# A change to a kernel

A Trainium2 kernel in Tile for eight cores. Each change is traced through the code before it is run; then its result is given, and at the end why.

## The inputs

From the reference program:

~~~python
D_MODEL = 1024
BATCH = 1
SEQ = 1024
DEPTH = 2
MEM_LEN = 256
EPS = 1e-6
Q_BLOCK = 128
A_HEADS = 8
A_QK_DIM = 64
A_V_DIM = 2 * A_QK_DIM
A_WIDTH = A_HEADS * A_V_DIM
B_WIDTH = D_MODEL // 2
CONV_W = 3
C_HEADS = 12
C_DIM = 128
C_WIDTH = C_HEADS * C_DIM
X_HEADS = 4
X_DIM = 128
X_WIDTH = X_HEADS * X_DIM
EVEN_MIX = A_WIDTH + B_WIDTH + X_WIDTH
ODD_MIX = C_WIDTH + X_WIDTH
EVEN_IN = 4 * A_WIDTH + 4 * B_WIDTH + 2 * X_WIDTH
ODD_IN = 4 * C_WIDTH + C_HEADS + 2 * X_WIDTH
kernel_name = "hybrid_diffattn_shortconv_fox_memxattn"
_drawn_inputs = setup_float32
def setup_float32(seed: int = 0) -> dict:
    key = jax.random.key(0)
    ks = jax.random.split(key, 32)
    it = iter(range(32))
    ne = (DEPTH + 1) // 2
    no = DEPTH // 2
    def nrm(shape, scale):
        return scale * jax.random.normal(ks[next(it)], shape, jnp.float32)
    def gain(shape):
        return 1.0 + 0.02 * jax.random.normal(ks[next(it)], shape, jnp.float32)
    return {
        "x": nrm((BATCH, SEQ, D_MODEL), 1.0),
        "mem": nrm((BATCH, MEM_LEN, D_MODEL), 1.0),
        "e_norm_g": gain((ne, D_MODEL)),
        "e_w_in": nrm((ne, D_MODEL, EVEN_IN), D_MODEL ** -0.5),
        "e_w_out": nrm((ne, EVEN_MIX, D_MODEL), EVEN_MIX ** -0.5),
        "e_a_q_norm_g": gain((ne, A_QK_DIM)),
        "e_a_k_norm_g": gain((ne, A_QK_DIM)),
        "e_a_lambda": nrm((ne, 4, A_QK_DIM), 0.1),
        "e_a_out_norm_g": gain((ne, A_V_DIM)),
        "e_b_conv_w": nrm((ne, CONV_W, B_WIDTH), CONV_W ** -0.5),
        "e_b_conv_b": nrm((ne, B_WIDTH), 0.02),
        "e_x_q_norm_g": gain((ne, X_DIM)),
        "e_x_k_norm_g": gain((ne, X_DIM)),
        "e_mem_norm_g": gain((ne, D_MODEL)),
        "e_w_mem_kv": nrm((ne, D_MODEL, 2 * X_WIDTH), D_MODEL ** -0.5),
        "o_norm_g": gain((no, D_MODEL)),
        "o_w_in": nrm((no, D_MODEL, ODD_IN), D_MODEL ** -0.5),
        "o_w_out": nrm((no, ODD_MIX, D_MODEL), ODD_MIX ** -0.5),
        "o_c_q_norm_g": gain((no, C_DIM)),
        "o_c_k_norm_g": gain((no, C_DIM)),
        "o_c_forget_b": 3.0 + nrm((no, C_HEADS), 0.5),
        "o_x_q_norm_g": gain((no, X_DIM)),
        "o_x_k_norm_g": gain((no, X_DIM)),
        "o_mem_norm_g": gain((no, D_MODEL)),
        "o_w_mem_kv": nrm((no, D_MODEL, 2 * X_WIDTH), D_MODEL ** -0.5),
    }
def setup_float32(seed=0):
    import zlib
    import numpy as np
    out = dict(_drawn_inputs(seed))
    spreads = {}
    factors = {'e_norm_g': 3.353,
     'e_a_q_norm_g': 8.0,
     'e_a_k_norm_g': 8.0,
     'e_a_out_norm_g': 8.0,
     'e_b_conv_b': 8.0,
     'e_x_q_norm_g': 8.0,
     'e_x_k_norm_g': 8.0,
     'e_mem_norm_g': 8.0,
     'o_norm_g': 8.0,
     'o_c_q_norm_g': 8.0,
     'o_c_k_norm_g': 8.0,
     'o_x_q_norm_g': 8.0,
     'o_x_k_norm_g': 8.0,
     'o_mem_norm_g': 8.0}
    for name, (base, spread) in spreads.items():
        noise = np.random.default_rng([zlib.crc32(name.encode()), seed]).standard_normal(out[name].shape)
        drawn = base * np.exp(spread * noise) if base else spread * noise
        out[name] = __import__('jax').numpy.asarray(drawn.astype(out[name].dtype))
    for name, factor in factors.items():
        out[name] = (out[name] * factor).astype(out[name].dtype)
    return out
def setup_inputs():
    return {k: jnp.asarray(v).astype(jnp.bfloat16) for k, v in setup_float32(0).items()}
~~~

## The kernel

This version passes the check below. Parts that the changes do not touch are left out, as marked.

~~~python
import bisect
import contextlib
import math
import concourse.bass as bass
from concourse import mybir
F32 = mybir.dt.float32
F16 = mybir.dt.float16
BF16 = mybir.dt.bfloat16
ALU = mybir.AluOpType
ACT = mybir.ActivationFunctionType
AX = mybir.AxisListType
GROUPS = [list(range(8))]
EPS = 1e-6
BIG = 1.0e30
def bc(ap, axis, n):
    a = ap.unsqueeze(axis)
    shape = list(a.shape)
    shape[axis] = n
    return a.broadcast_to(shape)
# ... lines 20 to 22 left out
class Plan:
# ... lines 24 to 30 left out
        self.slots = {}
    DEPTH = {"p": 2, "t": 2, "s": 4}
    def slot(self, tag, name):
# ... lines 34 to 43 left out
    def cells(self, ap):
        dims = list(ap.ap)
        ps, off = max(1, dims[0][0]), ap.offset
        if not isinstance(off, int):
# ... lines 48 to 55 left out
    def note(self, kind, name, args, kw):
        out = kw.get("out", args[0] if args else None)
        if out is None or not hasattr(out, "ap"):
# ... lines 59 to 61 left out
        ops = [a for a in ops if hasattr(a, "ap") and hasattr(a, "tensor")]
# ... lines 63 to 68 left out
        if kind == "P":
            d = max(0.04, n * (0.000513 if self.free["P"] > 28 else 0.00083))
# ... lines 71 to 73 left out
        elif kind == "V":
# ... lines 75 to 77 left out
            else:
                d = 0.065 + n * (0.00052 if half and "copy" in name else 0.00104)
# ... lines 80 to 133 left out
    def add(self, prio, gen, keys=(), kind=""):
        self.gens.append([prio, gen, self.end if self.gens else 0.0, list(keys), kind])
    def run(self):
        while self.gens:
            now = self.free["P"]
            best = None
            for q in self.gens:
                if any(k not in self.done for k in q[3]):
# ... lines 142 to 148 stand in the diff
            if best is None:
                raise ValueError([(q[0], [k for k in q[3] if k not in self.done]) for q in self.gens])
            q = best[1]
            self.free["P"] = max(now, best[2]) if best[2] < 1e9 else now
            self.end = best[2]
            try:
                with self.tc.high_priority() if q[1].gi_code.co_name.startswith("exch") else contextlib.nullcontext():
                    r = next(q[1])
            except StopIteration:
                self.gens.remove(q)
                continue
            LOG.append((best[2], self.free["P"], self.end, q[1].gi_code.co_name, q[0]))
            q[2] = self.end
            q[4], q[3] = (r[0], r[1:]) if isinstance(r, tuple) else (r or "", ())
# ... lines 163 to 172 left out
def kernel(tc, ins, outs):
# ... lines 174 to 182 left out
    v, s, g, pe = (Eng(plan, e, k) for e, k in ((nc.vector, "V"), (nc.scalar, "A"), (nc.gpsimd, "G"), (nc.tensor, "P")))
# ... lines 184 to 186 left out
    with contextlib.ExitStack() as st:
        cp = st.enter_context(tc.sbuf_pool(name="cp", bufs=1))
        wp = st.enter_context(tc.sbuf_pool(name="wp", bufs=1))
        w2 = st.enter_context(tc.sbuf_pool(name="w2", bufs=2))
        w3 = st.enter_context(tc.sbuf_pool(name="w3", bufs=3))
        pS = st.enter_context(tc.psum_pool(name="pS", bufs=4))
        pP = st.enter_context(tc.psum_pool(name="pP", bufs=2))
        pT = st.enter_context(tc.psum_pool(name="pT", bufs=2))
        def big(n):
            r = []
            for c in range(0, n, 512):
                t_ = pS.tile([128, 512], F32, name="big")
                plan.slot("s", t_[:].tensor.name)
# ... lines 200 to 203 left out
        def prj(dt=F32):
            t_ = pP.tile([128, 1024 if dt != F32 else 512], dt, name="prj")
            plan.slot("p", t_[:].tensor.name)
            return t_
        def tps(dt=F16):
            t_ = pT.tile([128, 1024 if dt != F32 else 512], dt, name="tps")
            plan.slot("t", t_[:].tensor.name)
            return t_
        def colload(dst, src, off, k0=0, k1=8):
            sync.dma_start(out=dst, in_=src[128 * k0:128 * k1, bass.ds(off, 128)].rearrange("(k p) c -> p k c", p=128))
        xt, memt = [None] * 8, [None] * 2
        W0c = wp.tile([128, 8, 1024], F16, name="W0c", tag="W0c")
        W0 = W0c[:, :, 0:512]
        Wc = W0c[:, :, 512:1024].rearrange("p k (b c) -> p k b c", b=4)
        Wx = wp.tile([128, 8, 256], F16, name="Wx", tag="Wx")
        Wm = [wp.tile([128, 8, 256], F16, name="Wm0", tag="Wm"), None]
        WO0 = wp.tile([128, 16, 1024], BF16, name="WO0", tag="WO")
        xs = wp.tile([128, 1024], BF16, name="xs")
        XT = wp.tile([128, 6, 1024], BF16, name="XT", tag="W1")
        W1_ = [None]
        n_x = [0]
        W1s = wp.tile([128, 8, 512], BF16, name="W1s")
        Wf = wp.tile([128, 8, 12], BF16, name="Wf")
# ... lines 227 to 230 left out
        def loadx(t):
            xt[t] = xtile(f"xt{t}")
            sync.dma_start(out=xt[t], in_=x[0, 128 * t:128 * (t + 1), :])
            plan.landed("x", t)
# ... lines 235 to 240 left out
        for i_, (nm, key) in enumerate((("ge", "e_norm_g"), ("gme", "e_mem_norm_g"), ("gmo", "o_mem_norm_g"), ("go", "o_norm_g"))):
# ... lines 242 to 247 left out
        for i_, (nm, key) in enumerate((("exq", "e_x_q_norm_g"), ("exk", "e_x_k_norm_g"), ("ocq", "o_c_q_norm_g"),
# ... lines 249 to 258 left out
        small.append(lambda: sync.dma_start(out=fb[:], in_=ins["o_c_forget_b"][0].partition_broadcast(128)))
        def some(n):
            for _ in range(n):
                if small:
                    small.pop(0)()
        v.memset(prow[:], 0.0)
        grow = cp.tile([8, 128], BF16, name="grow")
        loadx(0)
        sync.dma_start(out=grow[:], in_=ins["e_norm_g"][0].rearrange("(k p) -> k p", p=128))
# ... lines 268 to 276 stand in the diff
        for t in range(2):
            memt[t] = xtile(f"memt{t}")
            sync.dma_start(out=memt[t], in_=mem[0, 128 * t:128 * (t + 1), :])
            plan.landed("m", t)
        loadx(3)
        for b in range(2):
            colload(Wm[0][:, :, 128 * b:128 * (b + 1)].bitcast(BF16), ins["e_w_mem_kv"][0], pair_s * 128 + 512 * b)
            some(4)
        plan.landed("Wm", 0)
        some(99)
        plan.landed("prow")
        def loader():
            loadx(4)
# ... lines 290 to 293 left out
            loadx(5)
# ... lines 295 to 298 left out
            loadx(6)
            loadx(7)
# ... lines 301 to 310 left out
            plan.landed("ldo")
# ... lines 312 to 315 left out
        def load_W1(src):
            nc_off = [hA, hA + 1536, hB + 1536, hA + 3072, hB + 3072, hA + 4608]
            W1 = W1_[0] = wp.tile([128, 8, 768], BF16, name="W1", tag="W1")
# ... lines 319 to 321 left out
            for i, off in enumerate(nc_off):
                gate(W1[0:1, 0, 128 * i:128 * i + 1], src)
                colload(W1[:, :, 128 * i:128 * (i + 1)], wi1, off)
            plan.landed("W1")
        def load_W1s(src):
            for i, off in enumerate([hB, pair_s * 128 + 6156, hB + 4608, pair_s * 128 + 6668]):
                gate(W1s[0:1, 0, 128 * i:128 * i + 1], src)
                colload(W1s[:, :, 128 * i:128 * (i + 1)], wi1, off)
            plan.landed("W1s")
            Wm[1] = wp.tile([128, 8, 256], F16, name="Wm1", tag="Wm")
# ... lines 332 to 336 left out
        ones16 = cp.tile([128, 128], F16, name="ones16")
        g.memset(ones16[:], 1.0)
        id16 = cp.tile([128, 128], F16, name="id16")
        g.affine_select(out=id16[:], in_=ones16[:], compare_op=ALU.is_equal, fill=0.0, base=0,
                        pattern=[[-1, 128]], channel_multiplier=1)
        idb = cp.tile([128, 128], BF16, name="idb")
        g.tensor_copy(out=idb[:], in_=id16[:])
        nhalf = cp.tile([128, 8], F32, name="nhalf")
        g.memset(nhalf[:], -0.5)
        def rstd(dst, src, n):
            w_ = dst.shape[1]
            g.tensor_scalar(out=dst, in0=src, scalar1=1.0 / n, scalar2=EPS, op0=ALU.mult, op1=ALU.add)
            g.tensor_tensor(out=dst, in0=dst, in1=nhalf[:, 0:w_] if dst.shape[0] == 128 else nhalf[0:dst.shape[0], 0:w_], op=ALU.pow)
        uT = [wp.tile([128, 8, 514], BF16, name=f"uT{h}", tag=f"uT{h}") for h in range(2)]
        K0 = wp.tile([128, 1024], F16, name="K0")
        QKVZ = [wp.tile([128, 512], F16, name=f"qkvz{t}") for t in range(8)]
        Q0 = [[wp.tile([128, 128], F16, name=f"Q0{j}_{b}") for b in range(3)] for j in range(2)]
# ... lines 354 to 357 left out
        def rms_tok(src, dst):
            jk = w2.tile([128, 1024], BF16, name="sqj", tag="junk", bufs=1)
            ss = w3.tile([128, 1], F32, name="ss")
            s.activation(out=jk[:], in_=src, func=ACT.Square, accum_out=ss[:])
            rstd(dst, ss[:], 1024)
        v.memset(uT[0][:, :, 0:2], 0.0)
        zb = cp.tile([128, 256], BF16, name="zb")
        g.memset(zb[:], 0.0)
        cmask = cp.tile([128, 128], BF16, name="cmask")
        g.affine_select(out=cmask[:], in_=zb[:, 0:128], compare_op=ALU.is_ge, fill=BIG, base=0,
# ... lines 368 to 373 left out
        AL = wp.tile([128, 1024], F32, name="AL", tag="AL")
        g.iota(AL[:], pattern=[[1, 1024]], base=-896, channel_multiplier=0, allow_small_or_imprecise_dtypes=True)
        v.tensor_scalar(out=AL[:], in0=AL[:], scalar1=slope[:], scalar2=-1.0, op0=ALU.mult, op1=ALU.mult)
# ... lines 377 to 383 left out
        P = {}
        pcol = cp.tile([128, 64], F32, name="pcol")
        ge, gme, gmo, go = (pcol[:, 8 * i_:8 * i_ + 8] for i_ in range(4))
        def pcols(a):
            tp = tps(BF16)
            if a == 0:
                pe.transpose(tp[:, 0:8], grow[:], idb[0:8, 0:8])
                v.tensor_copy(out=pcol[:, 0:8], in_=tp[:, 0:8])
            elif a == 1:
                pe.transpose(tp[:, 0:2], qrow[:], idb[0:2, 0:2])
                v.tensor_copy(out=pcol[:, 32:34], in_=tp[:, 0:2])
            else:
                pe.transpose(tp[:, 0:64], prow[:], idb[0:64, 0:64])
                v.tensor_copy(out=pcol[:, 8:32], in_=tp[:, 8:32])
                v.tensor_copy(out=pcol[:, 34:64], in_=tp[:, 34:64])
        def prod(name, a, b, c):
            t_ = cp.tile([128, 1], F32, name=name)
            v.tensor_scalar(out=t_[:], in0=pcol[:, prows[a]:prows[a] + 1], scalar1=pcol[:, prows[b]:prows[b] + 1], scalar2=c,
                            op0=ALU.mult, op1=ALU.mult)
            return t_
        def params():
            P["gA0"] = prod("gA0", "aqg", "akg", -0.125)
# ... lines 406 to 412 left out
        def params1():
            goutf = cp.tile([128, 128], F32, name="goutf")
            v.tensor_scalar(out=goutf[:], in0=gout[:], scalar1=(1.0 - lam_init) * 0.5, scalar2=None, op0=ALU.mult)
            P["goutf"] = goutf
            lp = cp.tile([128, 2, 64], F32, name="lp")
            lam4 = lamr[:].rearrange("p (a d) -> p a d", a=4)
            v.tensor_tensor(out=lp[:], in0=lam4[:, 0:4:2, :], in1=lam4[:, 1:4:2, :], op=ALU.mult)
            ls = cp.tile([128, 2], F32, name="ls")
            v.tensor_reduce(out=ls[:], in_=lp[:], axis=AX.X, op=ALU.add)
# ... lines 422 to 427 left out
        def params2():
            P["gX0"] = prod("gX0", "exq", "exk", 128 ** -0.5)
            P["gC1"] = prod("gC1", "ocq", "ock", -(128 ** -0.5))
            P["gX1"] = prod("gX1", "oxq", "oxk", 128 ** -0.5)
            P["cwf"], P["cbf"] = pcol[:, 40:43], pcol[:, 43:44]
            xsT = wp.tile([128, 8, 128], BF16, name="xsT")
            P["xsT"] = xsT
        def resid():
            tp = tps(BF16)
            for k in range(8):
                pe.transpose(tp[:, 128 * k:128 * (k + 1)], xs[:, 128 * k:128 * (k + 1)], idb[:])
            v.tensor_copy(out=P["xsT"][:], in_=tp[:].rearrange("p (k q) -> p k q", k=8))
        def consts1():
            smask2 = cp.tile([128, 2, 256], BF16, name="smask2")
            for p_ in range(2):
                g.affine_select(out=smask2[:, p_, :], in_=zb[:], compare_op=ALU.is_ge, fill=BIG,
# ... lines 444 to 450 left out
            P["onesb"], P["idf"] = onesb, idf
# ... lines 452 to 456 left out
            P["smask"], P["onesf"], P["tri"] = smask, onesf, tri
        def fold(W, gk, k, eng):
# ... lines 459 to 461 left out
            else:
                eng.tensor_scalar(out=wk, in0=wk.bitcast(BF16), scalar1=gk[:, k:k + 1], scalar2=None, op0=ALU.mult)
        mT = wp.tile([128, 8, 256], BF16, name="mT")
        mkT = [wp.tile([128, 256], F16, name=f"mkT{l}") for l in range(2)]
        mv = [wp.tile([128, 2, 128], F16, name=f"mv{l}") for l in range(2)]
        def mem_norm(t):
            rms_tok(memt[t], rsm[:, t:t + 1])
            g.tensor_scalar(out=rsm5[:, t:t + 1], in0=rsm[:, t:t + 1], scalar1=0.5, scalar2=None, op0=ALU.mult)
            tp = prj(BF16)
            for k in range(8):
                pe.transpose(tp[:, 128 * k:128 * (k + 1)], memt[t][:, 128 * k:128 * (k + 1)], idb[:])
# ... lines 473 to 475 left out
        def mem_kv(l):
# ... lines 477 to 479 left out
            ps = prj()
            pr = ps[:].rearrange("p (t c) -> p t c", t=2)
            for t in range(2):
                for k in range(8):
                    pe.matmul(pr[:, t, :], lhsT=mT[:, k, 128 * t:128 * (t + 1)], rhs=Wm[l][:, k, :],
                              start=(k == 0), stop=(k == 7))
            ksq = w2.tile([128, 2, 128], F32, name="ksq", tag="qsq", bufs=1)
            kss = w3.tile([128, 2], F32, name="kss")
            for t in range(2):
                s.activation(out=mv[l][:, t, :], in_=pr[:, t, 128:256], func=ACT.Copy, scale=rsm5[:, t:t + 1])
                s.activation(out=ksq[:, t, :], in_=pr[:, t, 0:128], func=ACT.Square, scale=rsm[:, t:t + 1], accum_out=kss[:, t:t + 1])
            rstd(kss[:], kss[:], 128)
            g.tensor_tensor(out=kss[:], in0=kss[:], in1=rsm[:], op=ALU.mult)
            kn = w2.tile([128, 2, 128], F16, name="kn")
            v.tensor_tensor(out=kn[:], in0=pr[:, :, 0:128], in1=bc(kss[:], 2, 128), op=ALU.mult)
            yield "t"
            tp = tps()
# ... lines 497 to 500 left out
        def silu2(src, n, name, bufs=2, scale=0.5):
            th = w2.tile([128, n], F32, name="th" + name, bufs=bufs)
            s.activation(out=th[:], in_=src, func=ACT.Tanh, scale=scale)
            z = w3.tile([128, n], F32, name="z" + name, bufs=1 if name == "c" else 3 if name in "dx" else 2)
            v.scalar_tensor_tensor(out=z[:], in0=th[:], scalar=1.0, in1=src, op0=ALU.add, op1=ALU.mult)
            return z
        def softmax_rows(S, bias, name):
            nm = None
            for b, c0, c1 in S:
                nm0, nm = nm, w3.tile([128, 1], F32, name="nm" + name, bufs=4)
                v.tensor_tensor_reduce(out=b, in0=b, in1=bias[:, c0:c1], scale=1.0, scalar=nm0[:] if nm0 else 3.0e38,
                                       op0=ALU.add, op1=ALU.min, accum_out=nm[:])
            Pt = w2.tile([128, 1024], F16, name="P" + name)
            l = w3.tile([128, 2], F32, name="l" + name)
            for i, (b, c0, c1) in enumerate(S):
                s.activation(out=Pt[:, c0:c1], in_=b, func=ACT.Exp, bias=nm[:], scale=-1.0, accum_out=l[:, i:i + 1])
            rl = w3.tile([128, 1], F32, name="rl" + name)
            if len(S) == 2:
                v.tensor_tensor(out=l[:, 0:1], in0=l[:, 0:1], in1=l[:, 1:2], op=ALU.add)
            v.reciprocal(out=rl[:], in_=l[:, 0:1])
            return Pt, rl
        def exp_rows(ps, n, nm, name, w, sign=-1.0):
            Pt = w2.tile([128, w], F16, name="P" + name)
# ... lines 524 to 532 left out
        def head_norm(src, a, d, name):
            qsq = w2.tile([128, a, d], F32, name="qsq" + name, tag="qsq", bufs=1)
            s.activation(out=qsq[:], in_=src, func=ACT.Square)
            qss = w3.tile([128, a], F32, name="qss" + name)
            v.tensor_reduce(out=qss[:], in_=qsq[:], axis=AX.X, op=ALU.add)
            rstd(qss[:], qss[:], d)
            return qss
        def pv_finish(Pt, rl, nblk, vfn, gz, dst, on_act):
            tp = tps()
            for kb in range(nblk):
                pe.transpose(tp[:, 128 * kb:128 * (kb + 1)], Pt[:, 128 * kb:128 * (kb + 1)], id16[:])
            PT = w2.tile([128, 1024], F16, name="PT", bufs=2)
            if on_act:
                s.copy(out=PT[:, 0:128 * nblk], in_=tp[:, 0:128 * nblk])
# ... lines 547 to 549 left out
            o = tps(F32)
            for kb in range(nblk):
                pe.matmul(o[:, 0:128], lhsT=PT[:, 128 * kb:128 * (kb + 1)], rhs=vfn(kb), start=(kb == 0), stop=(kb == nblk - 1))
            y = w3.tile([128, 128], F16, name="y")
            v.scalar_tensor_tensor(out=y[:], in0=o[:, 0:128], scalar=rl[:], in1=gz, op0=ALU.mult, op1=ALU.mult)
            yield "t"
            y_out(y, dst)
        def y_out(y, dst):
            tp2 = tps()
            pe.transpose(tp2[:, 0:128], y[:], id16[:])
            v.tensor_copy(out=dst, in_=tp2[:, 0:128].rearrange("p (c r) -> p c r", c=4))
        ys = [[wp.tile([128, 8, 128], F16, name=f"ys{l}{h}", tag=f"ys{h}") for h in range(2)] for l in range(2)]
        h1 = [wp.tile([128, 8, 64], F32, name=f"h1{h}") for h in range(2)]
        def xattn(l, i, qT, gz):
            ps = big(256)[0][0]
            pe.matmul(ps[:, 0:256], lhsT=qT, rhs=mkT[l][:], start=True, stop=True)
            nm = rowmax(ps[:, 0:256], "x")
            Pt, rl = exp_rows(ps[:, 0:256], 256, nm, "x", 256, sign=1.0)
            yield "t"
            a = i % 2
            yield from pv_finish(Pt, rl, 2, lambda kb: mv[l][:, kb, :], gz, ys[l][i // 2][:, 4 * a:4 * a + 4, 64:96], True)
            mark("yx", l, i)
        def tile0(t):
            h, c0 = t // 4, 2 + 128 * (t % 4)
# ... lines 574 to 579 stand in the diff
            v.tensor_copy(out=uT[h][:, :, c0:c0 + 128], in_=tp[:].rearrange("p (k q) -> p k q", k=8))
            if t == 3:
                v.tensor_copy(out=uT[1][:, :, 0:2], in_=uT[0][:, :, 512:514])
            mark("uT", t)
            yield "p"
            if t == 0:
                for k in range(8):
                    fold(W0, ge, k, s if k % 2 else v)
            ps = prj()
# ... lines 589 to 596 left out
            qn = w3.tile([128, 4, 64], F16, name="qn")
            v.tensor_tensor(out=qn[:], in0=qk, in1=bc(qss[:], 2, 64), op=ALU.mult)
            yield ("t", ("par0",))
            tp = tps()
# ... lines 601 to 605 left out
            for j in range(2):
                r0 = 64 * j
                v.tensor_scalar(out=Qs[j][r0:r0 + 64, :], in0=tp[r0:r0 + 64, 0:128], scalar1=P["gA0"][r0:r0 + 64, :], scalar2=None, op0=ALU.mult)
# ... lines 609 to 612 left out
            for j in range(2):
                if j:
                    yield sk(n), ("par",)
                S = big(n)
                for b, c0, c1 in S:
                    pe.matmul(b, lhsT=Qs[j][:], rhs=K0[:, c0:c1], start=True, stop=True)
                Ps.append(softmax_rows(S, AL[:, 1024 - n:1024], f"d{j}"))
            D = []
            for j in range(2):
                d = w3.tile([128, 128], F16, name=f"diag{j}")
                v.tensor_scalar(out=d[:], in0=id16[:], scalar1=Ps[j][1][:], scalar2=P["nlam"][:] if j else None,
                                op0=ALU.mult, **(dict(op1=ALU.mult) if j else {}))
                D.append(d)
            z = silu2(A[:, 384:512], 128, "d")
            gz = w3.tile([128, 128], F32, name="gzd", bufs=2)
            g.tensor_tensor(out=gz[:], in0=z[:], in1=P["goutf"][:], op=ALU.mult)
            mark("S0", t)
            yield "t"
            AT = w2.tile([128, 1024], F16, name="PT", bufs=2)
            for q0 in range(0, t + 1, 4):
# ... lines 633 to 635 left out
                ap = tps(F32)
# ... lines 637 to 640 left out
                s.copy(out=AT[:, 128 * q0:128 * q1], in_=ap[:, 0:128 * (q1 - q0)])
            yield "t"
            o = tps(F32)
            for kb in range(t + 1):
                pe.matmul(o[:, 0:128], lhsT=AT[:, 128 * kb:128 * (kb + 1)], rhs=QKVZ[kb][:, 256:384], start=(kb == 0), stop=(kb == t))
            jk = w2.tile([128, 1024], BF16, name="osq", tag="junk", bufs=1)
            oss = w3.tile([128, 1], F32, name="oss")
            s.activation(out=jk[:, 0:128], in_=o[:, 0:128], func=ACT.Square, accum_out=oss[:])
            og = w3.tile([128, 128], F32, name="og", bufs=2)
            v.tensor_tensor(out=og[:], in0=o[:, 0:128], in1=gz[:], op=ALU.mult)
            rstd(oss[:], oss[:], 128)
            y = w3.tile([128, 128], F16, name="y")
            v.tensor_scalar(out=y[:], in0=og[:], scalar1=oss[:], scalar2=None, op0=ALU.mult)
            mark("o0", t)
# ... lines 655 to 657 left out
            mark("yd", 0, t)
        def x0(i):
# ... lines 660 to 665 left out
            ps = prj()
# ... lines 667 to 670 left out
            A = w2.tile([128, 256], F16, name="xqz")
            s.activation(out=A[:], in_=ps[:, 0:256], func=ACT.Copy, scale=rsp[:])
            jk = w2.tile([128, 1024], BF16, name="xsq", tag="junk", bufs=1)
            qss = w3.tile([128, 1], F32, name="xss")
            s.activation(out=jk[:, 0:128], in_=A[:, 0:128], func=ACT.Square, accum_out=qss[:])
            rstd(qss[:], qss[:], 128)
            z = silu2(A[:, 128:256], 128, "x")
            qn = w2.tile([128, 128], F16, name="xn")
            v.tensor_scalar(out=qn[:], in0=A[:, 0:128], scalar1=qss[:], scalar2=None, op0=ALU.mult)
            mark("px", i)
            yield "t"
            tp = tps()
            pe.transpose(tp[:, 0:128], qn[:], id16[:])
            xqT = w2.tile([128, 128], F16, name="xqT")
            s.activation(out=xqT[:], in_=tp[:, 0:128], func=ACT.Copy, scale=P["gX0"][:])
            yield "s1", ("mk", 0)
            yield from xattn(0, i, xqT[:], z[:])
        def conv(h):
# ... lines 689 to 694 left out
            def proj(b, off, n):
                ps = prj()
# ... lines 697 to 701 left out
            hl = w2.tile([128, 2, 5], BF16, name="hl")
# ... lines 703 to 705 left out
            pr = prj()
            for a in range(2):
                for o_, n_, sh, c_ in ((2, 128, 1, 0), (0, 2, 0, 126)):
                    for j in range(2):
                        pe.matmul(pr[:, 130 * a + o_:130 * a + o_ + n_],
                                  lhsT=hl[:, j, bass.ds(par_p + (2 * a + sh), 1)].broadcast_to([128, 128]),
                                  rhs=idb[:, c_:c_ + n_], start=(j == 0), stop=(j == 1))
            R = w2.tile([128, 2, 130], F32, name="Rr", bufs=1)
            s.copy(out=R[:], in_=pr[:, 0:260].rearrange("p (a q) -> p a q", a=2))
            R2 = R[:, :, 2:130]
            yield "p"
            pc = proj(1, 0, 130)
            bcs = w2.tile([128, 2, 130], F32, name="bcs", bufs=1)
            v.tensor_tensor(out=bcs[:], in0=pc, in1=R[:], op=ALU.mult)
            yield "p"
            ph = proj(0, 0, 130)
            tt = w2.tile([128, 2, 130], F32, name="tt", bufs=1)
            v.tensor_tensor(out=tt[:], in0=ph, in1=bcs[:], op=ALU.mult)
            g.tensor_tensor(out=tt[:], in0=tt[:], in1=R[:], op=ALU.mult)
            yield "p"
            cwf, cbf = P["cwf"], P["cbf"]
            c0 = w2.tile([128, 2, 128], F32, name="c0", bufs=1)
            g.tensor_scalar(out=c0[:], in0=tt[:, :, 2:130], scalar1=cwf[:, 2:3], scalar2=cbf[:], op0=ALU.mult, op1=ALU.add)
            v.scalar_tensor_tensor(out=c0[:], in0=tt[:, :, 1:129], scalar=cwf[:, 1:2], in1=c0[:], op0=ALU.mult, op1=ALU.add)
            v.scalar_tensor_tensor(out=c0[:], in0=tt[:, :, 0:128], scalar=cwf[:, 0:1], in1=c0[:], op0=ALU.mult, op1=ALU.add)
            g.tensor_tensor(out=c0[:], in0=c0[:], in1=R2, op=ALU.mult)
            pbb = proj(2, 2, 128)
            v.tensor_tensor(out=c0[:], in0=pbb, in1=c0[:], op=ALU.mult)
            yield "p"
            pbz = proj(3, 2, 128)
            zf = w2.tile([128, 2, 128], F32, name="zf", tag="bcs", bufs=1)
            v.tensor_tensor(out=zf[:], in0=pbz, in1=R2, op=ALU.mult)
            z = silu2(zf[:].rearrange("p a q -> p (a q)"), 256, "c", bufs=1)
            v.scalar_tensor_tensor(out=ys[0][h][:, :, 96:128], in0=z[:].rearrange("p (s r) -> p s r", s=8), scalar=0.5,
                                   in1=c0[:].rearrange("p a (c r) -> p (a c) r", c=4), op0=ALU.mult, op1=ALU.mult)
            mark("yc", h)
        def a2a(src, dst):
            with tc.collective(replica_groups=GROUPS, shared_outs=[dst], sems=1) as cc:
                (recv,) = cc.sems
                inc = cc.remote_dma_broadcast_einops(dst, src, remote_sem=recv, rearrange="R p S f -> S p R f")
                cc.wait_inc(recv, inc, acquire=[dst])
            plan.arrive(src, dst, 3.5)
        def allg(src, dst, pat):
            with tc.collective(replica_groups=GROUPS, shared_outs=[dst], sems=1) as cc:
                (recv,) = cc.sems
                inc = cc.remote_dma_broadcast_einops(dst, src, remote_sem=recv, repeat=pat)
                cc.wait_inc(recv, inc, acquire=[dst])
            plan.arrive(src, dst, 6.5)
        rows = [
            [[12 + j for j in range(4)], [8 + j for j in range(4)], list(range(8))],
            [[12 + j for j in range(4)], [3 * j + 1 for j in range(4)], [3 * (r // 2) + 2 * (r % 2) for r in range(8)]],
        ]
        def outproj(l, h, WO):
            rY = wp.tile([128, 8, 128], F16, name=f"rY{l}{h}", tag=f"rY{h}")
            a2a(ys[l][h][:], rY[:])
            P["rY"] = rY
            if (l, h) == (0, 0):
                load_W1(rY[0:1, 0, 0:1])
# ... lines 764 to 792 stand in the diff
                pe.matmul(pm[0:64, 0:1], lhsT=sq[:, k, :], rhs=P["onesb"][:, 0:1], start=(k == 0), stop=(k == 7))
            rs = w2.tile([64, 1], F32, name="rs")
            v.tensor_scalar(out=rs[:], in0=pm[0:64, 0:1], scalar1=1.0 / 1024, scalar2=EPS, op0=ALU.mult, op1=ALU.add)
            g.tensor_tensor(out=rs[:], in0=rs[:], in1=nhalf[0:64, 0:1], op=ALU.pow)
            yield "t"
            rb = tps(F32)
            pe.matmul(rb[:, 0:64], lhsT=rs[:].broadcast_to([64, 128]), rhs=P["idf"][:], start=True, stop=True)
            uS = w2.tile([128, 8, 64], F16, name="uS", bufs=1)
            v.tensor_tensor(out=uS[:], in0=hg[:], in1=bc(rb[:, 0:64], 1, 8), op=ALU.mult)
            uR[h] = wp.tile([128, 8, 2, 256], F16, name=f"uR{h}", tag=f"uT{h}")
            with tc.collective(replica_groups=GROUPS, shared_outs=[uR[h][:]], sems=1) as cc:
                (recv,) = cc.sems
                inc = 0
                for e in range(2):
                    inc += cc.remote_dma_broadcast_einops(uR[h][:, :, e, :].rearrange("p k (R r) -> p k R r", R=8),
                                                          uS[:, :, 32 * e:32 * e + 32], remote_sem=recv, repeat="R p k r -> S p k R r")
                cc.wait_inc(recv, inc, acquire=[uR[h][:]])
            plan.arrive(uS[:], uR[h][:], 6.5)
            if h == 0:
                load_W1s(uR[0][0:1, 0, 0, 0:1])
            else:
                load_WO1(uR[1][0:1, 0, 0, 0:1])
            mark("AG", h)
            yield
        WO1 = [None]
        K1 = wp.tile([128, 2, 1024], F16, name="K1", tag="Wx")
        QKV1 = [None] * 8
        VZ1 = [wp.tile([128, 256], F16, name=f"vz{t}") for t in range(8)]
        Bc = [wp.tile([128, 1024], F32, name=f"Bc{j}", tag=("AL", "Bc1")[j]) for j in range(2)]
        lf = wp.tile([128, 8, 2], F32, name="lf")
        pre = wp.tile([128, 8, 2], F32, name="pre")
        def load_WO1(src):
            WO1[0] = wp.tile([128, 16, 1024], BF16, name="WO1", tag="WO")
            for a in range(4):
                gate(WO1[0][0:1, 4 * a, 0:1], src)
                sync.dma_start(
                    out=WO1[0][:, 4 * a:4 * a + 4, :],
                    in_=ins["o_w_out"][0][512 * a:512 * a + 512, :].rearrange("(k p) c -> p k c", p=128))
            plan.landed("WO1")
        def gates(h):
            if h == 0:
                Wf2 = cp.tile([128, 8, 2], F16, name="Wf2")
# ... lines 835 to 838 left out
                P["Wf2"], P["fb2"] = Wf2, fb2
                v.memset(pre[:, 0, :], 0.0)
            pf = tps(F32)
            for t in range(4):
                for k in range(8):
                    pe.matmul(pf[:, 2 * t:2 * t + 2], lhsT=ut(h, t, k), rhs=P["Wf2"][:, k, :], start=(k == 0), stop=(k == 7))
            fx = w2.tile([128, 4, 2], F32, name="fx")
            v.tensor_tensor(out=fx[:], in0=pf[:, 0:8].rearrange("p (a b) -> p a b", a=4), in1=bc(P["fb2"][:], 1, 4), op=ALU.add)
            fm = w2.tile([128, 4, 2], F32, name="fm")
            v.tensor_scalar(out=fm[:], in0=fx[:], scalar1=0.0, scalar2=None, op0=ALU.min)
            fa = w2.tile([128, 4, 2], F32, name="fa")
            v.scalar_tensor_tensor(out=fa[:], in0=fm[:], scalar=2.0, in1=fx[:], op0=ALU.mult, op1=ALU.subtract)
# ... lines 851 to 853 left out
            for t in range(4 * h, min(7, 4 * h + 4)):
                v.tensor_tensor(out=pre[:, t + 1, :], in0=pre[:, t, :], in1=lf[:, t, :], op=ALU.add)
            yield "t"
            pc = tps(F32)
            pe.matmul(pc[:, 0:8], lhsT=P["tri"][:], rhs=lf[:, 4 * h:4 * h + 4, :].rearrange("p a b -> p (a b)"), start=True, stop=False)
            pe.matmul(pc[:, 0:8], lhsT=P["onesf"][:], rhs=pre[:, 4 * h:4 * h + 4, :].rearrange("p a b -> p (a b)"), start=False, stop=True)
            cum = w2.tile([128, 8], F32, name="cum")
            v.tensor_copy(out=cum[:], in_=pc[:, 0:8])
            spl = w2.tile([128, 3, 8], BF16, name="spl")
# ... lines 863 to 866 left out
            for j in range(2):
                yield ("t",) + (("S0", 7),)
                pb = tps(F32)
                for t in range(4):
                    for i in range(3):
                        pe.matmul(pb[:, 128 * t:128 * t + 128], lhsT=spl[:, i, 2 * t + j:2 * t + j + 1].broadcast_to([128, 128]),
                                  rhs=idb[:], start=(i == 0), stop=(i == 2))
                s.copy(out=Bc[j][:, 512 * h:512 * h + 512], in_=pb[:])
                mark("Bc", j, h)
        def fox(l, qT, j, nblk, mask, mlo, vfn, gz, dst):
            n = 128 * nblk
            S = big(n)
            for b, c0, c1 in S:
                pe.matmul(b, lhsT=qT, rhs=K1[:, j, c0:c1], start=True, stop=c1 <= mlo)
                if c1 > mlo:
                    pe.matmul(b[:, mlo - c0:c1 - c0], lhsT=idb[:], rhs=mask, start=False, stop=True)
            Pt, rl = softmax_rows(S, Bc[j][:, 0:n], f"d{j}")
# ... lines 884 to 887 left out
        def tile1(t):
            h = t // 4
            ps = prj()
            W1 = W1_[0]
            for k in range(8):
                pe.matmul(ps[:], lhsT=ut(h, t % 4, k), rhs=W1[:, k, 0:512], start=(k == 0), stop=(k == 7))
                if k == 3:
                    yield
            A = QKV1[t] = wp.tile([128, 512], F16, name=f"qkv1{t}", tag=f"qkvz{t}" if t > 3 else f"qkv1{t}")
            s.copy(out=A[:], in_=ps[:])
            yield "p"
            ps2 = prj()
            for k in range(8):
                pe.matmul(ps2[:, 0:256], lhsT=ut(h, t % 4, k), rhs=W1[:, k, 512:768], start=(k == 0), stop=(k == 7))
            s.activation(out=VZ1[t][:], in_=ps2[:, 0:256], func=ACT.Copy, scale=0.5)
            qk = A[:, 0:384].rearrange("p (a d) -> p a d", a=3)
            qss = head_norm(qk, 3, 128, "1")
            qn = w2.tile([128, 3, 128], F16, name="qn1")
            v.tensor_tensor(out=qn[:], in0=qk, in1=bc(qss[:], 2, 128), op=ALU.mult)
            yield ("t",) + tuple(("px", q) for q in range(4))
# ... lines 908 to 914 stand in the diff
            yield (sk(128 * t + 128), ("Bc", 0, h)) + tuple(("K1", q) for q in range(t))
            a, e = (t % 4) // 2, t % 2
            yield from fox(1, qT[:], 0, t + 1, cmask[:], 128 * t, lambda kb: QKV1[kb][:, 384:512],
                           lambda: silu2(VZ1[t][:, 128:256], 128, "d", scale=1.0)[:],
                           ys[1][h][:, 4 * a:4 * a + 4, 32 * e:32 * e + 32])
            mark("yd", 1, t)
        def b1(i, prio):
            h, a = i // 2, i % 2
            ps = prj()
            for k in range(8):
                pe.matmul(ps[:], lhsT=uR[h][:, k, bass.ds(par_p, 1), 128 * a:128 * a + 128].rearrange("p a q -> p (a q)"), rhs=W1s[:, k, :], start=(k == 0), stop=(k == 7))
                if k == 3:
                    yield
            A = w2.tile([128, 512], F16, name="bqz")
            s.copy(out=A[:], in_=ps[:])
            qk = A[:, 0:256].rearrange("p (a d) -> p a d", a=2)
            qss = head_norm(qk, 2, 128, "2")
            qn = w2.tile([128, 2, 128], F16, name="qn2")
            v.tensor_tensor(out=qn[:], in0=qk, in1=bc(qss[:], 2, 128), op=ALU.mult)
            gz = silu2(A[:, 256:512], 256, "b", bufs=1)
            yield "t"
            tp = tps()
            for b in range(2):
                pe.transpose(tp[:, 128 * b:128 * (b + 1)], qn[:, b, :], id16[:])
            qT = w2.tile([128, 2, 128], F16, name="qT2")
            s.activation(out=qT[:, 0, :], in_=tp[:, 0:128], func=ACT.Copy, scale=P["gC1"][:])
            s.activation(out=qT[:, 1, :], in_=tp[:, 128:256], func=ACT.Copy, scale=P["gX1"][:])
            n = 256 * i + 256
            def foxb():
                yield from fox(1, qT[:, 0, :], 1, 2 * i + 2, P["smask"][:], 256 * i, lambda kb: VZ1[kb][:, 0:128], gz[:, 0:128],
                               ys[1][h][:, 4 * a:4 * a + 4, 96:128])
                mark("yb", i)
            plan.add(prio, foxb(), [("Bc", 1, h)] + [("K1", q) for q in range(2 * i + 2)], sk(n))
# ... lines 948 to 976 stand in the diff
            yield
        add = plan.add
        for t in range(8):
            add(t + 10 * (t // 4), tile0(t), [("x", t)] + ([("uT", t - 1)] if t else []), "p")
        add(-5, loader(), [("uT", 0)])
        add(0.1, once(par0, "par0"), [("uT", 0), ("x", 1)], "t")
        add(0.4, once(par, "par"), [("uT", 2), ("prow",)], "t")
        add(0.5, once(consts1, "con"), [("uT", 0)])
        add(0.6, mem_norm(0), [("uT", 1), ("m", 0)], "p")
        add(0.7, mem_norm(1), [("uT", 1), ("m", 1)], "p")
        add(0.8, mem_kv(0), [("mT", 0), ("mT", 1), ("par",), ("Wm", 0)])
        add(3.5, once(resid, "res"), [("xs",), ("par",)], "t")
        for i in range(4):
# ... lines 990 to 1003 stand in the diff
~~~

## The check

Each version is built for the chip and then run in the instruction-level simulator with its race detector on. The run must end, and the outputs must be finite and agree with the reference within bounds. A version can fail by a data race, a semaphore race, a deadlock, NaN or inf, wrong values, a read of memory that it has not written, or a refusal by the build. The simulator fills memory that was never written with NaN and refuses most reads of bytes that still belong to an earlier tile. Tile gives a tile its slot at its first write; tiles of one tag take their slots in the order in which the code first writes them, while other ready work may be reordered; a deadlock over slots is found when the kernel is built. The race detector takes semaphore waits and drains, with what follows from them, as order. Queue order serves between TensorE's matmuls and transposes, except in the row-tile case below; on another engine it does not order a compute instruction's write after an earlier compute instruction's read, whatever the distance. It also counts as data races, when nothing orders them, two engines on one PSUM bank and 32-partition quadrant, reads included; two matmuls from different row tiles of one tiling mode into one bank and quadrant; and two Pool instructions in which different Q7 cores both read or both write the same 16 partitions, the cores being counted from each operand's start partition. A wait on an engine's compute instruction covers its earlier compute instructions. Most reads of SBUF or PSUM bytes last written under another tensor's name are refused, padding included.

## Change 1, to the kernel above

~~~diff
--- before.py
+++ after.py
@@ -142,7 +142,7 @@
                     continue
                 slot = max([self.avail(q[4])] + [self.done[k] for k in q[3]])
                 est = max(q[2], slot)
-                sure = max(q[2] + (1.2 if q[4][:1] in ("t", "s") else 0.3), slot + 0.3)
+                sure = est - 0.4 if q[0] < 0.05 and q[0] != 0 else max(q[2] + (1.2 if q[4][:1] in ("t", "s") else 0.3), slot + 0.3)
                 rank = (0.0 if sure <= now + 0.05 else sure, q[0])
                 if best is None or rank < best[0]:
                     best = (rank, q, est)
@@ -268,9 +268,10 @@
         for k in range(0, 8, 4):
             for b in range(4):
                 colload(W0[:, k:k + 4, 128 * b:128 * (b + 1)].bitcast(BF16), wi0, pid_s * 128 + 1024 * b, k, k + 4)
+            if k == 0:
+                loadx(1)
         for r_, src_ in enumerate((aq, ak)):
             sync.dma_start(out=qrow[r_:r_ + 1, :].rearrange("p (a d) -> p a d", a=2), in_=bc(src_, 1, 2))
-        loadx(1)
         some(4)
         loadx(2)
         some(4)
@@ -574,6 +575,9 @@
             rms_tok(xt[t], rsx[:, 1 + t:2 + t])
             if t == 0:
                 pcols(0)
+                wu = tps(F32)
+                for k in range(14):
+                    pe.matmul(wu[:, 0:256], lhsT=idb[:], rhs=zb[:], start=(k == 0), stop=(k == 13))
             tp = prj(BF16)
             for k in range(8):
                 pe.transpose(tp[:, 128 * k:128 * (k + 1)], xt[t][:, 128 * k:128 * (k + 1)], idb[:])
@@ -764,29 +768,32 @@
             yield "p"
             kts = [(rY[:, 2 * j:2 * j + 2, 64 + 32 * b:96 + 32 * b], rows[l][b][j]) for b in range(2) for j in range(4)]
             kts += [(rY[:, r, 0:64], rows[l][2][r]) for r in range(8)]
-            ps = prj()
-            for m in range(8):
-                for i, (rh, row_) in enumerate(kts):
-                    pe.matmul(ps[:, 64 * m:64 * m + 64], lhsT=WO[:, row_, 128 * m:128 * m + 128], rhs=rh,
-                              start=(i == 0), stop=(i == 15))
-                if m == 3:
-                    yield
-            yield ps[:]
+            for q in range(2):
+                ps = prj()
+                for m in range(4):
+                    for i, (rh, row_) in enumerate(kts):
+                        pe.matmul(ps[:, 64 * m:64 * m + 64], lhsT=WO[:, row_, 128 * (4 * q + m):128 * (4 * q + m) + 128], rhs=rh,
+                                  start=(i == 0), stop=(i == 15))
+                yield ps[:, 0:256].rearrange("p (k q) -> p k q", k=4)
         uR = [None, None]
         def ut(h, t, k):
             return uR[h][:, k, t % 2, 128 * (t // 2):128 * (t // 2) + 128]
         def exch0(h):
-            ps = None
+            hT = h1[h]
+            sq = w2.tile([128, 8, 64], BF16, name="hsq", tag="hsq", bufs=1)
+            hg = w2.tile([128, 8, 64], F32, name="hg", tag="hg", bufs=1)
+            k0 = 0
             for ps in outproj(0, h, WO0):
-                if not hasattr(ps, "tensor"):
+                if isinstance(ps, str):
                     yield ps
-            hT = h1[h]
-            p3 = ps.rearrange("p (k q) -> p k q", k=8)
-            v.tensor_tensor(out=hT[:], in0=p3, in1=P["xsT"][:, :, 64 * h:64 * h + 64], op=ALU.add)
-            sq = w2.tile([128, 8, 64], BF16, name="hsq", tag="hsq", bufs=1)
-            s.activation(out=sq[:], in_=hT[:], func=ACT.Square)
-            hg = w2.tile([128, 8, 64], F32, name="hg", tag="hg", bufs=1)
-            v.tensor_tensor(out=hg[:], in0=hT[:], in1=bc(go, 2, 64), op=ALU.mult)
+                    continue
+                k1 = k0 + 4
+                v.tensor_tensor(out=hT[:, k0:k1], in0=ps, in1=P["xsT"][:, k0:k1, 64 * h:64 * h + 64], op=ALU.add)
+                s.activation(out=sq[:, k0:k1], in_=hT[:, k0:k1], func=ACT.Square)
+                v.tensor_tensor(out=hg[:, k0:k1], in0=hT[:, k0:k1], in1=bc(go[:, k0:k1], 2, 64), op=ALU.mult)
+                if not k0:
+                    yield "p"
+                k0 = k1
             yield "t"
             pm = tps(F32)
             for k in range(8):
@@ -908,7 +915,7 @@
             tp = tps()
             for b in range(3):
                 pe.transpose(tp[:, 128 * b:128 * (b + 1)], qn[:, b, :], id16[:])
-            qT = w2.tile([128, 128], F16, name="qT1")
+            qT = w2.tile([128, 128], F16, name="qT1", bufs=5)
             s.activation(out=qT[:], in_=tp[:, 0:128], func=ACT.Copy, scale=P["gC1"][:])
             v.tensor_copy(out=K1[:, :, 128 * t:128 * (t + 1)], in_=tp[:, 128:384].rearrange("p (j q) -> p j q", j=2))
             mark("K1", t)
@@ -948,29 +955,35 @@
             plan.add(prio + 0.2, xattn(1, i, qT[:, 1, :], gz[:, 128:256]), [("mk", 1)], "s1")
             yield
         def exch1(h):
-            ps = None
+            h2T = w2.tile([128, 8, 64], BF16, name="h2T", tag="hsq", bufs=1)
+            h2 = w2.tile([64, 1024], BF16, name="h2", bufs=1)
+            fin = wp.tile([64, 8, 1024], BF16, name=f"fin{h}", tag="W0c")
+            def finish(q):
+                tp = tps(BF16)
+                for k in range(4):
+                    pe.transpose(tp[0:64, 128 * k:128 * k + 128], h2T[:, 4 * q + k, :], idb[:])
+                c = slice(512 * q, 512 * q + 512)
+                s.copy(out=h2[:, c], in_=tp[0:64, 0:512])
+                allg(h2[:, c], fin[:, :, c], "R p f -> S p R f")
+                for a in range(2):
+                    for e in range(2):
+                        r0 = 512 * h + 256 * a + 128 * e
+                        (nc.sync if e else nc.scalar).dma_start(
+                            out=out[0, r0:r0 + 128, c].rearrange("(c r) d -> r c d", c=4),
+                            in_=fin[32 * e:32 * e + 32, 4 * a:4 * a + 4, c])
+            q = 0
             for ps in outproj(1, h, WO1[0]):
-                if not hasattr(ps, "tensor"):
+                if isinstance(ps, str):
                     yield ps
-            h2T = w2.tile([128, 8, 64], BF16, name="h2T", tag="hsq", bufs=1)
-            v.tensor_tensor(out=h2T[:], in0=ps.rearrange("p (k q) -> p k q", k=8), in1=h1[h][:], op=ALU.add)
-            yield "t"
-            tp = tps(BF16)
-            for k in range(8):
-                pe.transpose(tp[0:64, 128 * k:128 * k + 128], h2T[:, k, :], idb[:])
-            h2 = w2.tile([64, 1024], BF16, name="h2", bufs=1)
-            s.copy(out=h2[:, 0:512], in_=tp[0:64, 0:512])
-            v.tensor_copy(out=h2[:, 512:1024], in_=tp[0:64, 512:1024])
-            yield
-            fin = wp.tile([64, 8, 1024], BF16, name=f"fin{h}", tag="W0c")
-            allg(h2[:], fin[:], "R p f -> S p R f")
-            yield
-            for a in range(2):
-                for e in range(2):
-                    r0 = 512 * h + 256 * a + 128 * e
-                    (nc.sync if e else nc.scalar).dma_start(
-                        out=out[0, r0:r0 + 128, :].rearrange("(c r) d -> r c d", c=4),
-                        in_=fin[32 * e:32 * e + 32, 4 * a:4 * a + 4, :])
+                    continue
+                v.tensor_tensor(out=h2T[:, 4 * q:4 * q + 4], in0=ps, in1=h1[h][:, 4 * q:4 * q + 4], op=ALU.add)
+                if not q:
+                    yield "p"
+                else:
+                    finish(0)
+                    yield "t"
+                    finish(1)
+                q += 1
         def once(fn, key):
             fn()
             mark(key)
@@ -990,14 +1003,15 @@
             add(2 * i + 1.5 + 10 * (i // 2), x0(i), [("uT", 2 * i + 1), ("par",), ("ldx",)] + ([("Wx",)] if i else []), "p" if i else "")
         for h in range(2):
             add(2.5 + 13 * h, conv(h), [("uT", 4 * h + 3), ("Wc",) if h else ("par",), ("ldc",)], "p" if h else "")
-            add(-1 + h, exch0(h), [("yd", 0, 4 * h + t) for t in range(4)] + [("yx", 0, 2 * h), ("yx", 0, 2 * h + 1), ("yc", h), ("con",), ("res",), ("ldo",)])
+            add(-2 + h, exch0(h), [("yd", 0, 4 * h + t) for t in range(4)] + [("yx", 0, 2 * h), ("yx", 0, 2 * h + 1), ("yc", h), ("con",), ("res",), ("ldo",)])
         for h in range(2):
             add(20 + 10 * h, gates(h), [("AG", h), ("Wf",)], "t")
             for t in range(4):
-                add(20.5 + 10 * h + t, tile1(4 * h + t), [("AG", h), ("W1",)] + ([("o0", 7)] if h else []), "p")
+                add(20.5 + 10 * h + (3 - t if h else t), tile1(4 * h + t), [("AG", h), ("W1",)] + ([("o0", 7)] if h else []), "p")
             for i in range(2):
-                add(22 + 10 * h + 2 * i, b1(2 * h + i, 22.1 + 10 * h + 2 * i), [("AG", h), ("W1s",)], "p")
-            add(-1 + h, exch1(h), [("yd", 1, 4 * h + t) for t in range(4)] + [("yx", 1, 2 * h), ("yx", 1, 2 * h + 1), ("yb", 2 * h), ("yb", 2 * h + 1), ("WO1",)])
+                pr = 20.6 + 10 * h + 2 * (1 - i if h else i) + (0 if h else 1.5)
+                add(pr, b1(2 * h + i, pr + 0.1), [("AG", h), ("W1s",)], "p")
+            add(-2 + h, exch1(h), [("yd", 1, 4 * h + t) for t in range(4)] + [("yx", 1, 2 * h), ("yx", 1, 2 * h + 1), ("yb", 2 * h), ("yb", 2 * h + 1), ("WO1",)])
         add(21, mem_kv(1), [("AG", 0), ("Wm", 1)])
         with tc.manual_schedule(engines={mybir.EngineType.PE}):
             plan.run()
~~~

### Trace

**1. Hunks, in order.**
- `run`: `sure` becomes `est - 0.4` for priorities below 0.05 other than 0 (loader -5, exch0/exch1 -2 and -1).
- `loadx(1)` moves between the two `k` halves of the W0 load.
- tile0, t=0: `wu = tps(F32)` plus 14 matmuls of `idb` by `zb`.
- `outproj`: two `prj` tiles of 256 columns replace one of 512, and the bare mid yield goes.
- `exch0`: `sq`, `hg` and `hT` are filled by halves, with a `yield "p"` between.
- `qT1`: bufs 2 becomes 5.
- `exch1`: `finish(q)` makes two transposes groups, two `allg` and eight stores instead of four, on `h2`, `fin` and `h2T`.
- Priorities: exch -2+h; tile1 and b1 of h=1 reversed.

**2. Scheduler.** `sure=est-0.4 if cond else ...` covers the whole right side, since the conditional expression binds last. `est` and `free["P"]` steer only the order of generators; `keys` not in `done` still skip a generator. Choosing an exch up to 0.45 early means PE idles on a real wait. Could an open `prj` slot be overtaken into a cycle? tile1 and b1 each keep one `prj` open at their `k == 3` yield, and `pP` has two. The new exch asks for "p" and takes `self.avail("p")` into `est`; for `sure`, 0.4 is subtracted from that. `avail` itself is left out. The removed bare yield in outproj also takes away one place where a `prj` stayed half filled, so this exposure shrinks.

**3. Moved load.** x order stays x0, x1, x2, memt0, so the slots of `xtile` are asked for in the same order. `tile0(1)` still keys on `("x", 1)`, and Tile supplies the wait on the actual DMA. `qrow` and `grow` rows are unaffected. Closed by `xt[t] = xtile(...)` preceding its own DMA.

**4. Warm-up.** Who writes the operands? `g.memset(zb[:], 0.0)` over [128,256] and `g.tensor_copy(out=idb[:], in_=id16[:])` are issued before any generator runs. Shapes: K=128, M=128, N=256, fp32 into one 2 KiB bank. Matmul 0 has start, 1 to 12 have neither, 13 has stop; zeros are added. The first matmul clears the written-bits of that bank, as the Trainium skill's PSUM page says for `first_mm`; does another open group share the bank? pT tiles are one bank each with two slots: `pcols(0)` takes one, `wu` the other. No reader exists, so the release follows the writers, all on PE; the next tile in that slot is written by PE as well, full row tiles, so queue order serves. Planner accounting of an unread slot sits in left-out lines; on what is printed it can only bend the order of picks.

**5. outproj loops.** q=0: m=0..3 write columns 0..255, with weights columns `128*(0+m)`. q=1: m=3 reads columns 896..1023. Each 64-column group runs i=0..15 to its end before the next starts in the bank, so a later start clears bits of finished groups only; data stays. Yielded view is [128,4,64].

What else does outproj yield? `yield "p"` only, a string, passed on by `isinstance(ps, str)`. The bare yield, which would be None, is gone, so no None reaches `tensor_tensor`.

**6. exch0.** First trip k0=0, k1=4: hT[:,0:4], sq, hg written from `ps`, then `yield "p"`. Second trip k0=4, k1=8: columns 4..7, no yield, loop ends. `bc(go[:, 4:8], 2, 64)` is [128,4,64]; `P["xsT"][:, 4:8, 64h:64h+64]` matches. All eight k of `sq` are written before the pm matmuls, and all of `hg` before `uS`. One PSUM input per Vector instruction. Vector reads the q=0 bank while PE writes q=1 in the other `prj` slot, a different bank.

Single-buffer `hg`: could exch0(1) write it before exch0(0) reads it for uS? exch0(1) needs ("yd",0,7) and then its own exchange, and its priority is worse (-1 against -2). The order holds.

**7. Reversed tile1 and qT1.** Priorities for h=1: t=7 at 30.5, 6 at 31.5, 5 at 32.5, 4 at 33.5. tile1(7) writes its qT1, marks K1 7, then waits on `("K1", q) for q in range(7)`. Thus qT1 of 7, 6, 5 and 4 can all be live: four slots, with one for a leftover of h=0. Two buffers would have blocked on the third; five suffices unless two h=0 tiles are still unread. Those have priorities at most 23.5 and arrive long before AG 1. While it waits, tile1(7) holds no PSUM tile; `qn1` has been read by its transposes, A and VZ1 are per t, and `silu2` runs inside the lambda later. Cost: 3 x 256 B = 768 bytes; the total cannot be formed.

Does QKV1[7] overwrite tile0's qkvz7 early? The key `("o0", 7)` still stands for h=1.

**8. Reversed b1.** h=0: 22.1 and 24.1; h=1: i=3 at 30.6, i=2 at 32.6. `foxb` for i=3 waits for K1 0..7, including tile1(4) at 33.5. Meanwhile qT2 (2 buffers) and gz (`zb`, 2) hold i=3 and i=2: exactly two. No third b1 follows, so tile1(4) is not behind them. The h=0 pair must be consumed first; their keys concern K1 0..3 and Bc of h=0, reached before AG 1's arrival. ys[1][1] regions per i are disjoint. Close enough to watch, yet no cycle shows.

**9. exch1.** q=0: h2T[:,0:4] written, `yield "p"`. q=1: h2T[:,4:8], then `finish(0)` transposes k 0..3 into tp[0:64, 0:512], copies to h2[:,0:512], exchanges into fin[:,:,0:512], and stores four pieces. `yield "t"`, then `finish(1)` with c=512..1023. Does closure `q` leak? `finish` takes q as parameter. tp cells read are the ones written.

h2's second half is disjoint from the first half being sent. fin's halves are disjoint, and each store reads only `c`, after `cc.wait_inc(..., acquire=[dst])`. The `tc.collective`s of the two halves have different `recv`s, so increments of the two halves do not meet one wait. fin0 and fin1 share W0c with one slot: fin1's first collective must follow eight stores of fin0; Tile's release covers all accessors. A cycle needs exch1(1) to reach `finish(0)` before exch1(0)'s `finish(1)`; exch1(0) has the better priority and a single "t" to pass, while exch1(1) has two "p" stages after its own exchange.

Stores have [32,4,512] per piece: 32 partitions, 1 KiB runs, and rows r0..r0+127 cover 512 rows per h; columns are split in two. Output is complete.

**10. Weighing.** No certain fault was found. The riskiest new access is the second `allg` into part of `fin`, closed by its own `recv` and `acquire=[dst]`; behind it come the qT1 and qT2 holds under reversed order, closed by `bufs=5` and by only two b1 per half. The remaining danger is a slot deadlock decided in left-out planner lines. Forecast: the version should pass.

Verdict before the run: it passes the check (chance of passing: 77 in 100).

### Result

The version passed the check.

## Why change 1 passed

A near version deadlocked:

~~~text
concourse.bass_interp.DeadlockException: Deadlock detected!
Tile qT1_2987 (needed by I-2988, InstActivation from kernel.py::169) is waiting for a slot of tag 'qT1' (without tag= or offset=, a tile's tag is its name) of pool 'w2' (bufs=2); all of that tag's slots are held by qT1_2700, qT1_2962.
Tile zd_3205 (needed by I-3206, InstTensorScalarPtr from kernel.py::169) is waiting for a slot of tag 'zd' (without tag= or offset=, a tile's tag is its name) of pool 'w3' (bufs=3); all of that tag's slots are held by zd_3081, zd_3122, zd_3153.
If the tiles on a line above must be live at the same time, raise bufs= for their tag or give some of them another tag.
[cut]
~~~

From that version to this one:

~~~diff
--- before.py
+++ after.py
@@ -916,5 +916,5 @@
             for b in range(3):
                 pe.transpose(tp[:, 128 * b:128 * (b + 1)], qn[:, b, :], id16[:])
-            qT = w2.tile([128, 128], F16, name="qT1")
+            qT = w2.tile([128, 128], F16, name="qT1", bufs=5)
             s.activation(out=qT[:], in_=tp[:, 0:128], func=ACT.Copy, scale=P["gC1"][:])
             v.tensor_copy(out=K1[:, :, 128 * t:128 * (t + 1)], in_=tp[:, 128:384].rearrange("p (j q) -> p j q", j=2))
~~~

The change reverses the h=1 tiles with `(3 - t if h else t)`, so tile1(7) starts first. Each tile writes `qT`, marks `K1`, then yields on `("K1", q) for q in range(t)`. Its `qT1` is read only inside `fox`, so the copies for tiles 7, 6 and 5 stay live until tile1(4) has marked `K1`; with tile 4's own that makes four.

`bufs=5` holds all four and one more. The near version differs in that argument alone and was found deadlocked: `qT1_2987` waits while both slots of `bufs=2` are held by `qT1_2700` and `qT1_2962`. The message does not say which tiles these are; two of the h=1 tiles are likely. The likely ring: the third activation cannot run, its `tps` tile is not released, and the later transposes that would complete `K1` stand ahead of the holders' score matmuls in the PE order. The `zd` line, with three slots held, is likely a consequence, since `bufs=5` alone removed it.

The rule comes from the message and the code: tiles live together under one tag need as many slots. In the kernel before the change, ascending order meant that the `K1` keys a tile waited on were those of earlier tiles, and two slots served.

On a chip. No chip run of this version is shown, and a pass in the simulator leaves that open.

The trace in hindsight. Step 7 decided it: it counted four live `qT1` tiles, said that "Two buffers would have blocked on the third", and closed the risk with `bufs=5`; the near run bears it out. The recounts agree: 3 x 256 B = 768, priorities 30.5 to 33.5, 22.1/24.1 and 30.6/32.6. Step 4's "full row tiles" is unsupported: `pcols(1)` transposes two rows into a `tps` tile, and which tile follows `wu` cannot be read off. Step 2 rests on the left-out `avail`. Step 7's "arrive long before AG 1" and step 8's "before AG 1's arrival" are guesses. Step 8 also leaves out a key: `xattn(1, i, qT[:, 1, :], gz[:, 128:256])` reads `qT2` and `zb` too, and it waits for `("mk", 1)`. Step 6's "in the other `prj` slot" is not fixed by the code, since another generator may take a `prj` tile at the `yield "p"`; in that case the wait for the slot orders the two. The pass settles the slot-deadlock doubt of steps 8 to 10 for this schedule as built, since a deadlock over slots is found when the kernel is built.

To carry over. When a change reverses the order in which generators start, and each holds a tile across a wait for keys that the others mark, count the tiles held until the last key comes and compare that with the tag's `bufs`.
